# A change to a kernel

A Trainium2 kernel in raw Bass. Each change is traced through the code before it is run; then its result is given, and at the end why.

## The inputs

From the reference program:

~~~python
D_MODEL = 1024
BATCH = 1
SEQ = 256
DEPTH = 2
HEAD_DIM = 128
MOBA_HEADS = 4
RET_HEADS = 4
MOBA_BLOCK = 256
MOBA_TOPK = 3
MOBA_QCHUNK = 32
RET_CHUNK = 128
CONV_WIDTH = 3
PEER_HEADS = 8
PEER_NKEYS = 128
PEER_NEXPERTS = PEER_NKEYS * PEER_NKEYS
PEER_TOPK = 16
PEER_DKEY = 256
PEER_TOKCHUNK = 128
ROPE_THETA = 10000.0
EPS = 1e-6
N_EVEN = (DEPTH + 1) // 2
N_ODD = DEPTH // 2
MOBA_W = MOBA_HEADS * HEAD_DIM
RET_W = RET_HEADS * HEAD_DIM
EVEN_SPLITS = (MOBA_W, MOBA_W, MOBA_W, RET_W, RET_W, RET_W, RET_W)
EVEN_IN = sum(EVEN_SPLITS)
EVEN_OUT_IN = MOBA_W + RET_W
DEPTH_2 = 1
N_META = 16
BLOCK = 128
PAD_FRONT = BLOCK - N_META
HEAD_DIM_2 = 64
FOX_HEADS = 8
SWA_Q_HEADS = 8
SWA_KV_HEADS = 2
WINDOW = 128
N_BUCKETS = 32
MAX_DISTANCE = 128
D_FF = 2816
NEG = -1e30
FORGET_BIAS_INIT = 2.0
FOX_W = FOX_HEADS * HEAD_DIM_2
SWA_QW = SWA_Q_HEADS * HEAD_DIM_2
SWA_KVW = SWA_KV_HEADS * HEAD_DIM_2
D_IN = 3 * FOX_W + FOX_HEADS + SWA_QW + 2 * SWA_KVW + 2 * D_MODEL
def setup_inputs(seed=0):
    out = dict(first_inputs(seed))
    for name, value in second_inputs(seed + 1).items():
        if name != "x":
            out[name + "_2"] = value
    return out
def setup_inputs(seed=0):
    import zlib
    import numpy as np
    out = dict(_drawn_inputs(seed))
    spreads = {}
    factors = {'norm_ffn': 4.555,
     'forget_bias_2': 38.912,
     'fox_q_norm_2': 3.734,
     'fox_k_norm_2': 4.102,
     'swa_q_norm_2': 5.887,
     'swa_k_norm_2': 5.759,
     'swa_sinks_2': 8.0}
    for name, (base, spread) in spreads.items():
        noise = np.random.default_rng([zlib.crc32(name.encode()), seed]).standard_normal(out[name].shape)
        drawn = base * np.exp(spread * noise) if base else spread * noise
        out[name] = __import__('jax').numpy.asarray(drawn.astype(out[name].dtype))
    for name, factor in factors.items():
        out[name] = (out[name] * factor).astype(out[name].dtype)
    return out
~~~

## The kernel

This version passes the check below. Parts that the changes do not touch are left out, as marked.

~~~python
from contextlib import ExitStack
import numpy as np
import concourse.bass as bass
from concourse import mybir
ALU = mybir.AluOpType
ACT = mybir.ActivationFunctionType
AX = mybir.AxisListType
F32 = mybir.dt.float32
F32R = mybir.dt.float32r
F16 = mybir.dt.float16
U32 = mybir.dt.uint32
P = 128
D = 1024
K = D // P
S = 256
META = 16
# ... lines 17 to 19 left out
NT = S // P
# ... lines 21 to 23 left out
RING = 4
AHEAD = 2
HELD = 40
HALF = 64
NKEYS = 128
PH = 8
TOPK = 16
GATE_SCALE = 2.0 ** 15
CANDS = 4 * TOPK + 4 * (TOPK - 4)
CHUNKS = NKEYS
# ... lines 34 to 42 left out
for _j in range(1, 16):
# ... lines 44 to 62 left out
for _j in range(2, QK2):
    MIX_ITEMS += [("proj", _j), ("mean", _j - 1)]
# ... lines 65 to 68 left out
SEGMENTS = [("up", None, 0, 24), ("upcoef", None, 24, 16), ("pair", 0, 40, 40), ("pair", 40, 80, 8),
            ("down", 48, None, 16), ("upcoef", None, 88, 16), ("pair", 64, 104, 16), ("pair", 80, 120, 8),
            ("down", 88, None, 32), ("down", 120, None, 8)]
# ... lines 72 to 80 stand in the diff
          ("evenout", K)]
for _l in range(2):
    if _l == 1:
        STAGES += [("norm2", 1), ("odd", len(ODD_ITEMS)), ("oddout", K)]
    STAGES += [(f"norm{2 * _l + 1}", 1), (f"query{_l}", len(QUERY_ITEMS))]
    for _x, (_kind, _e, _h, _steps) in enumerate(SEGMENTS):
        if _x == 1:
            STAGES += [(f"turn{_l}", 2)]
# ... lines 89 to 93 left out
W0 = {}
_n = 0
for _name, _count in STAGES:
    W0[_name] = _n
    _n += _count
def plan_slots():
    slots, base = [], {}
    def linear(name, items, kinds, array, first=0):
        base[name] = len(slots)
        n = first
        for i, (kind, j) in enumerate(items):
# ... lines 105 to 110 left out
        base[name] = len(slots)
# ... lines 112 to 122 left out
        for x, (kind, e, h, steps) in enumerate(SEGMENTS):
# ... lines 124 to 134 left out
    for g in range(GATES):
        slots.append(("gate_in", g, D, ("gate", g)))
    base["branch"] = len(slots)
    for c in range(K):
        slots.append(("branch", c, D, ("item", W0["branch"] + 2 * c + 1)))
    out("mixout", "mix_out", [D])
    linear("ffn2", FFN_ITEMS, ("ffgate", "ffup"), "ffn2_in")
    out("ffn2out", "ffn2_out", ff_out)
    return slots, base
# ... lines 144 to 150 stand in the diff
for _name, _count in [("ident", P), ("rot", P), ("inv_d", P), ("inv_head", P), ("inv_half", P), ("iota", P),
                      ("causal", S), ("gains", 8 * K),
# ... lines 153 to 160 left out
        self.sem, self.n = sem, 0
    def up(self):
        self.n += 1
        return 1
def build(nc, a):
    with ExitStack() as ctx:
        def sb(name, shape, dt=F32):
            return ctx.enter_context(nc.sbuf_tensor(name, shape, dt))
# ... lines 169 to 178 left out
        desk = sb("desk", [P, 3 * 2 * (P + 4 * HALF)])
# ... lines 180 to 184 left out
        hot_second = [rows[:, b, 0:P, :] for b in range(3)] + [rstd[:, 0:2 * P].bitcast(F16).rearrange("p (e t) -> p e t", t=4)]
# ... lines 186 to 189 left out
        weighed = sb("weighed", [P, 2, 4, S], F32R)
        gate2 = [desk[:, 0:K * S].rearrange("p (k t) -> p k t", k=K), gate_b]
        picks = sb("picks", [P, 4, S], F16)
# ... lines 193 to 198 stand in the diff
        acc = ctx.enter_context(nc.psum_tensor("acc", [P, 4, 512], F32))
        work = ctx.enter_context(nc.psum_tensor("work", [P, 4, 512], F32))
# ... lines 201 to 203 left out
        ident, iota = cst("ident"), cst("iota")
# ... lines 205 to 208 left out
        def view(group, shape, arena=arena):
            n = int(np.prod(shape))
            at = used.get(group, 0)
            used[group] = at + n
            assert used[group] <= ARENA, group
            v = arena[:, at:at + n]
            names = "abcd"[:len(shape)]
            if len(shape) > 1:
                v = v.rearrange(f"p ({' '.join(names)}) -> p {' '.join(names)}",
                                **{x: s for x, s in zip(names[1:], shape[1:])})
            return v
# ... lines 220 to 234 left out
        u_pad = view("odd", [2, S + 2])
        y_tmp = view("odd", [2, 2, S])
# ... lines 237 to 255 stand in the diff
        coef = arena[:, HELD * S:].rearrange("p (t e) -> p t e", e=HALF)
        ff_hi, ff_lo = [view("ffn", [FC, TA], arena_parts) for _ in range(2)]
# ... lines 258 to 280 left out
        const_in, const2_in, keys_in = sem("const_in"), sem("const2_in"), sem("keys_in")
        landed = [sem(f"landed{r}") for r in range(RING)]
# ... lines 283 to 285 left out
        hi_ready, lo_ready = sem("hi_ready"), sem("lo_ready")
# ... lines 287 to 289 left out
        normed_ready, stream_ready = sem("normed_ready"), sem("stream_ready")
# ... lines 291 to 296 left out
        gate_diff_ready, gate_exp_ready, picks_ready = sem("gate_diff_ready"), sem("gate_exp_ready"), sem("picks_ready")
# ... lines 298 to 306 left out
        vec = Tally(sem("vec_step"))
# ... lines 308 to 322 left out
        def split_hi(act, n, i=0, slots=4, step=1):
            if n >= RING:
                act.wait_ge(*used_by_pe(n - RING, i, step))
            act.wait_ge(landed[n % RING], i * (16 * slots // RING) + 16 * (n // RING + 1))
            width = SLOTS[n][2]
            act.activation(ring_hi[:, n % RING, 0:width], ring[:, n % RING, 0:width], ACT.Copy).then_inc(hi_ready, 1)
        def split_lo(eng, n, i=0, slots=4):
            eng.wait_ge(hi_ready, i * slots + (n + 1))
            width = SLOTS[n][2]
            eng.tensor_tensor(ring_lo[:, n % RING, 0:width], ring[:, n % RING, 0:width], ring_hi[:, n % RING, 0:width].bitcast(F32), ALU.subtract).then_inc(lo_ready, 1)
# ... lines 333 to 346 left out
        def _(sp):
            def load(n):
                src, width = source(n)
                if n >= RING:
                    sp.wait_ge(lo_ready, n - RING + 1)
                sp.dma_start(ring[:, n % RING, 0:width], src).then_inc(landed[n % RING], 16)
            def expert_loads(l):
                for x, (kind, e, h, steps) in enumerate(SEGMENTS):
                    base, per = SLOT0[f"expert{l}.{x}"], 4 * SLOTS_OF[kind]
                    for q in range(per):
                        load(base + q)
                    with sp.Fori(0, steps // 4 - 1) as i:
                        for q in range(per, 2 * per):
                            n = base + q
                            array, index, _, _ = SLOTS[n]
                            sp.wait_ge(lo_ready, i * per + (n - RING + 1))
                            sp.dma_start(ring[:, n % RING, :], a[array][i * 4 + index]).then_inc(landed[n % RING], 16)
# ... lines 364 to 370 left out
            for l in range(2):
# ... lines 372 to 375 left out
                n += 2 * CHUNKS
# ... lines 377 to 381 left out
            sp.wait_ge(stored, 16)
        @block.gpsimd
# ... lines 384 to 396 stand in the diff
            pool.memset(forget[:, :, :], 0.0).then_inc(memset_done, 1)
            pool.wait_ge(memset_done, 3)
# ... lines 399 to 404 left out
            pool.wait_ge(lo_ready, HEAD_SLOTS[0])
# ... lines 406 to 408 left out
            pool.dma_start(a["scratch"].rearrange("q h d -> h q d"),
                           table_out[0:FOXH, :].unsqueeze(1).to_broadcast([FOXH, P, DTAB])).then_inc(table_stored, 16)
# ... lines 411 to 417 left out
        def _(pe):
# ... lines 419 to 426 left out
            def project(w, n, cols):
                width = cols.stop - cols.start
                wait_bank(pe, w)
                pe.wait_ge(lo_ready, n + 1)
# ... lines 431 to 433 left out
            def project_two(w, n, cols, norm):
# ... lines 435 to 437 left out
                pe.wait_ge(lo_ready, n + 2)
                for k in range(K):
                    pe.wait_ge(normed_ready, K * norm + k + 1)
# ... lines 441 to 444 left out
            def values(w, n, slots, tiles):
                wait_bank(pe, w)
                pe.wait_ge(lo_ready, n + slots)
# ... lines 448 to 475 left out
            def moba():
                w0 = W0["moba"]
                for i, (kind, u) in enumerate(MOBA_ITEMS):
# ... lines 479 to 489 left out
                    else:
                        h = u
                        for t in range(NT):
                            pe.wait_ge(*freed(w0 + MOBA_ITEMS.index(("turn", NT * h + t))))
# ... lines 494 to 497 left out
            def retention():
                w0, n = W0["ret"], SLOT0["ret"]
# ... lines 500 to 521 left out
            def linear(name, hi, lo, width, blocks=K):
                n = SLOT0[name]
                for c in range(K):
                    w = W0[name] + c
                    wait_bank(pe, w)
                    for k in range(blocks):
                        if k % K == 0:
                            pe.wait_ge(lo_ready, n + k // K + 1)
# ... lines 530 to 532 left out
            def peer(l):
                n = SLOT0[f"query{l}"]
                for i, (kind, j) in enumerate(QUERY_ITEMS):
                    w = W0[f"query{l}"] + i
                    if kind == "query":
# ... lines 538 to 540 left out
                            project(w, n, XS)
                        n += 1
                    else:
# ... lines 544 to 551 stand in the diff
                def up(n, w, i=0, slots=4, step=1, coef_item=None):
                    pe.wait_ge(bank_free[w % 4], i * step + w // 4)
                    pe.wait_ge(lo_ready, i * slots + (n + 1))
                    for k in range(K):
                        mm = product3(pe, work[:, w % 4, 0:S], n, k, normed_hi[:, k, XS], normed_lo[:, k, XS], k == 0, k == K - 1)
                        if coef_item is not None and k == K // 2 - 1:
                            coefficients(*coef_item, i)
                    mm.then_inc(bank_done[w % 4], 1)
                def down(n, e, i=0, slots=4):
                    pe.wait_ge(chunk_ready, i * 4 + (l * CHUNKS + e + 1))
                    pe.wait_ge(lo_ready, i * slots + (n + 1))
# ... lines 563 to 566 left out
                def coefficients(w, count, i=0, step=3):
                    pe.wait_ge(bank_free[w % 4], i * step + w // 4)
                    for b in range(2):
                        pe.wait_ge(hots_ready, i * 16 + (2 * count + b + 1))
                        for t in range(4):
                            y = 4 * b + t
                            for x in range(2):
                                at = (2 * count + b) % 4
                                mm = pe.matmul(work[:, w % 4, y * HALF:(y + 1) * HALF], hot_second[at][:, :, t], hot_gated[at][:, x, :, t], start=(x == 0), stop=(x == 1))
# ... lines 576 to 582 stand in the diff
                            pe.wait_ge(picks_ready, NT * l + t + 1)
# ... lines 584 to 593 stand in the diff
                            elif h is not None:
                                up(n, w0 + step * j, i, per, step)
                                n += 1
# ... lines 597 to 603 stand in the diff
                        with pe.Fori(0, (steps - head - tail) // 4) as i:
                            four(head, i)
                    if tail:
                        four(steps - tail, 0)
                    if kind == "upcoef":
                        built += S // 8
            def odd():
                project_two(W0["odd"], SLOT0["odd"], XS, 2)
# ... lines 612 to 619 left out
            def mix():
                w0, n = W0["mix"], SLOT0["mix"]
# ... lines 622 to 653 left out
            def half_gate(x, u):
# ... lines 655 to 657 left out
                if first:
                    if x and g % 2 == 0:
                        pe.wait_ge(gate_free, b + 1)
                    pe.wait_ge(lo_ready, n + 1)
# ... lines 662 to 665 left out
            def attend(name, n_before):
                w0 = W0[name]
# ... lines 668 to 671 left out
                for i, (kind, u) in enumerate(FOX_ITEMS):
                    w = w0 + i
                    h, t = u // NT, u % NT
                    keys = META + P * (t + 1)
# ... lines 676 to 693 left out
                    else:
# ... lines 695 to 699 left out
                        for t in range(NT):
                            keys = META + P * (t + 1)
# ... lines 702 to 750 left out
        def _(act):
# ... lines 752 to 774 left out
            def empty(w, dst, src, func=ACT.Copy):
                act.wait_ge(*done(w))
                act.activation(dst, src, func).then_inc(bank_free[w % 4], 1)
# ... lines 778 to 791 left out
            def softmax(items, w0, name, scores, n_before, width_of, turn_copy, beside=lambda u: None):
                for i, (kind, u) in enumerate(items):
                    w = w0 + i
                    if kind == "score":
                        act.wait_ge(scores_ready, n_before + u + 1)
                        row = scores[:, u % 4, 0:width_of(u)]
                        act.activation(row, row, ACT.Exp, bias=small[:, 8 + u % 4:9 + u % 4], accum_out=small[:, 12 + u % 4:13 + u % 4]).then_inc(exp_ready, 1)
# ... lines 799 to 801 left out
            def moba():
                w0 = W0["moba"]
                def turn_copy(w, u, i):
                    h, t = u // NT, u % NT
                    if h >= 2:
                        act.wait_ge(*done(w0 + MOBA_ITEMS.index(("mix", h - 2))))
# ... lines 808 to 824 left out
            def peer(l):
                n = SLOT0[f"query{l}"]
                for i, (kind, j) in enumerate(QUERY_ITEMS):
                    w = W0[f"query{l}"] + i
                    if kind == "query":
                        split_to(n)
# ... lines 831 to 840 stand in the diff
                        act.wait_ge(chunk_ready, i * 4 + (l * CHUNKS + h - HELD + 1))
                    else:
                        act.wait_ge(stream_ready, 2 * l + 1)
                    act.activation(hidden[:, bass.ds(i * 4 + h % HELD, 1), :].squeeze(1) if not isinstance(i, int) else hidden[:, h % HELD, :],
                                   work[:, w % 4, 0:S], ACT.Gelu).then_inc(bank_free[w % 4], 1)
                def store_coef(w, at, i=0, step=3):
# ... lines 847 to 854 stand in the diff
                            act.activation(gate_rest[:, t * P:(t + 1) * P], work[:, w % 4, 2 * P:3 * P], ACT.Copy, scale=GATE_SCALE)
                            act.activation(picks[:, 0:2, t * P:(t + 1) * P], work[:, w % 4, 0:2 * P].rearrange("p (x q) -> p x q", x=2), ACT.Copy).then_inc(bank_free[w % 4], 1)
                    w0, base, slots, step = W0[f"expert{l}.{x}"], SLOT0[f"expert{l}.{x}"], SLOTS_OF[kind], ITEMS_OF[kind]
                    if kind == "upcoef" and x > 1:
# ... lines 859 to 864 stand in the diff
                            if kind == "upcoef":
                                store_coef(w0 + step * j + 1, 16 * j, i)
                            if h is not None:
                                gelu(w0 + step * j, h + j, i, step)
                            if kind == "upcoef":
                                store_coef(w0 + step * j + 2, 16 * j + 8, i)
                    four(0, 0)
# ... lines 872 to 880 stand in the diff
                ahead[0] = SLOT0[f"expert{l}.{len(SEGMENTS) - 1}"] + SEGMENTS[-1][3] + AHEAD
            def odd():
                for i, (kind, c) in enumerate(ODD_ITEMS):
                    split_to(SLOT0["odd"] + i)
# ... lines 885 to 898 left out
            def mix():
                w0, n = W0["mix"], SLOT0["mix"]
                for i, (kind, j) in enumerate(MIX_ITEMS):
# ... lines 902 to 907 left out
                    if kind == "forget":
# ... lines 909 to 911 left out
                        act.activation(forget[0:FOXH, 3, :], forget[0:FOXH, 2, :], ACT.Exp, scale=-1.0).then_inc(own.sem, own.up())
                        act.wait_ge(own.sem, own.n)
                        act.activation(forget[0:FOXH, 4, :], forget[0:FOXH, 3, :], ACT.Ln, bias=1.0).then_inc(forget_out, 1)
                    elif kind == "proj":
# ... lines 916 to 919 left out
                        if j >= 2:
                            act.wait_ge(*done(w0 + MIX_ITEMS.index(("mean", j - 2))))
# ... lines 922 to 938 left out
            def attend(name, n_before):
                w0 = W0[name]
                fox = name == "fox"
                def turn_copy(w, u, i):
                    h, t = u // NT, u % NT
                    if h >= 2:
                        act.wait_ge(*done(w0 + FOX_ITEMS.index(("mix", h - 2))))
# ... lines 946 to 980 left out
        def _(dve):
            def step():
                dve.wait_ge(vec.sem, vec.n)
# ... lines 984 to 1027 left out
            def soft_rows(items, name, scores, n_before, addend, scale, width_of, sink, out, beside=lambda u: None):
                w0 = W0[name]
                normalised = [0]
                def normalise_to(last):
                    while normalised[0] <= last:
# ... lines 1033 to 1038 left out
                        dve.tensor_scalar(row, row, total, None, ALU.mult).then_inc(probs_ready, 1)
                        normalised[0] += 1
                for i, (kind, u) in enumerate(items):
# ... lines 1042 to 1044 left out
                    if kind == "score":
                        normalise_to(u - 2)
                        if u >= 4:
                            dve.wait_ge(*done(w0 + items.index(("turn", u - 4))))
                        dve.wait_ge(*done(w))
                        dve.scalar_tensor_tensor(row, work[:, w % 4, 0:n], scale, addend(u), ALU.mult, ALU.add).then_inc(bank_free[w % 4], 1)
# ... lines 1051 to 1058 left out
                        dve.tensor_reduce(small[:, 8 + u % 4:9 + u % 4], row, AX.X, ALU.max, negate=True).then_inc(scores_ready, 1)
# ... lines 1060 to 1065 left out
            def moba():
                def out(w, h):
# ... lines 1068 to 1070 left out
                    dve.wait_ge(*freed(W0["ret"] + RET_ITEMS.index(("gate", h))))
                    dve.tensor_tensor(ret1[:, h, :], ret1[:, h, :], silu1[:, h, :], ALU.mult).then_inc(vec.sem, vec.up())
# ... lines 1073 to 1076 left out
            def retention():
                n = SLOT0["ret"]
                for i, (kind, h) in enumerate(RET_ITEMS):
# ... lines 1080 to 1083 left out
                    elif kind == "mean":
# ... lines 1085 to 1087 left out
                        dve.tensor_tensor(ret1[:, h, :], ret1[:, h, :], retms[:, h, :], ALU.mult).then_inc(vec.sem, vec.up())
                        step()
                    elif kind == "inner":
# ... lines 1091 to 1093 left out
                        dve.tensor_tensor(inner1[:, h % 2, :], work[:, w % 4, 0:384], decay[:, h, :], ALU.mult).then_inc(vec.sem, vec.up())
# ... lines 1095 to 1097 left out
            def residual(name, n, cols, scale=1.0, slots=1):
                width = cols.stop - cols.start
                for c in range(K):
# ... lines 1101 to 1103 left out
                    dve.scalar_tensor_tensor(stream[:, c, cols], work[:, w % 4, 0:width], scale, stream[:, c, cols], ALU.mult, ALU.add).then_inc(bank_free[w % 4], 1)
# ... lines 1105 to 1107 left out
            def top16(dst, at, src, tmp, n):
                for r in range(n):
                    ins = dve.max(dst(r)[:, 0:8], src(r))
                ins.then_inc(vec.sem, vec.up())
                step()
                for r in range(n):
                    dve.max_index(at(r)[:, 0:8], dst(r)[:, 0:8], src(r))
                    ins = dve.match_replace(tmp(r), dst(r)[:, 0:8], src(r), -3.0e38)
                ins.then_inc(vec.sem, vec.up())
                step()
                for r in range(n):
                    ins = dve.max(dst(r)[:, 8:16], tmp(r))
                ins.then_inc(vec.sem, vec.up())
                step()
                for r in range(n):
# ... lines 1123 to 1137 stand in the diff
                        part_shape = [P, PH, rows, width]
                        dve.tensor_tensor(part, hp[:, :, 0, i0:i0 + rows].unsqueeze(3).to_broadcast(part_shape),
# ... lines 1140 to 1145 stand in the diff
                    step()
                    dve.tensor_copy(psum8[:, t, 1, :], top[:, :, 0]).then_inc(vec.sem, vec.up())
                    step()
                    dve.tensor_tensor(top, top, psum8[:, t, 1, :].unsqueeze(2).to_broadcast([P, PH, TOPK]), ALU.subtract).then_inc(gate_diff_ready, 1)
# ... lines 1150 to 1156 stand in the diff
                    step()
                    for x in range(2):
                        dve.scalar_tensor_tensor(pair_ab[:, 2 + x, :], pair_f[:, 2, :], float(TOPK), pair_ab[:, x, :], ALU.is_ge, ALU.mult).then_inc(vec.sem, vec.up())
                    step()
# ... lines 1161 to 1176 stand in the diff
                    dve.reciprocal(psum8[:, t, 0, :], psum8[:, t, 0, :]).then_inc(vec.sem, vec.up())
                    step()
                    dve.tensor_tensor(gate, gate, psum8[:, t, 0, :].unsqueeze(2).to_broadcast([P, PH, TOPK]), ALU.mult).then_inc(picks_ready, 1)
# ... lines 1180 to 1185 stand in the diff
                step()
                dve.tensor_tensor(picks[:, 3, :], gate_rest, picks[:, 2, :], ALU.subtract).then_inc(vec.sem, vec.up())
                step()
                c0 = l * CHUNKS
                def one_hots(count, tok, h0, w, i, pace=3):
                    for b in range(2):
                        if w is not None:
# ... lines 1193 to 1197 left out
                        at = (2 * count + b) % 4
                        first, second = hot_first[at], hot_second[at]
                        dve.tensor_tensor(first, keys4[:, h0:h0 + HALF, :], of(0, 1).to_broadcast([P, HALF, 4]), ALU.is_equal).then_inc(hots_used, 1)
                        dve.tensor_tensor(second, keys4[:, :, :], of(1, 1).to_broadcast([P, P, 4]), ALU.is_equal)
                        dve.wait_ge(hots_used, i * 16 + (2 * count + b + 1))
                        shape = [P, 2, HALF, 4]
                        dve.tensor_tensor(hot_gated[at], first.unsqueeze(1).to_broadcast(shape), of(2, 2).unsqueeze(2).to_broadcast(shape), ALU.mult).then_inc(hots_ready, 1)
                def weigh(e, i):
# ... lines 1206 to 1211 left out
                    at = 2 * (c0 + e)
                    dve.tensor_tensor(product[:, e % 2, :], hid, co, ALU.mult).then_inc(coef_read, 1)
                    dve.wait_ge(coef_read, i * 8 + (at + 1))
                    dve.tensor_copy(weighed[:, 0, e % 4, :], product[:, e % 2, :]).then_inc(coef_read, 1)
                    dve.wait_ge(coef_read, i * 8 + (at + 2))
                    dve.tensor_tensor(weighed[:, 1, e % 4, :], product[:, e % 2, :], weighed[:, 0, e % 4, :].bitcast(F32), ALU.subtract).then_inc(chunk_ready, 1)
                built = l * 2 * S // 8
                for x, (kind, e, h, steps) in enumerate(SEGMENTS):
                    if x == 0:
# ... lines 1221 to 1228 stand in the diff
                    if x in (2, 6):
                        for b in range(4):
                            dve.wait_ge(*freed(w0 - 4 + b))
                    elif kind == "upcoef" and (l or x > 1):
                        dve.wait_ge(chunk_ready, c0 + h0)
                    elif e is not None:
                        last = max(W0[f"expert{l}.{z}"] + (c - h2) * ITEMS_OF[kind2] for z, (kind2, _, h2, steps2) in enumerate(SEGMENTS)
                                   if h2 is not None for c in range(e, e + steps) if h2 <= c < h2 + steps2)
                        for b in range(4):
                            dve.wait_ge(*freed(last - b))
                    def four(at, i):
                        for j in range(at, at + 4):
                            if e is not None:
                                weigh(e + j, i)
                            for y in range(slots):
                                n = base + j * slots + lead + y
                                if kind != "upcoef" and n >= base + lead + (x == 4):
                                    split_lo(dve, n, i, 4 * slots)
                            if kind == "upcoef":
                                for y in range(2):
                                    if y:
                                        split_lo(dve, base + j + lead, i)
                                    w = w0 + pace * (j - 1) + 1 + y if j else None
                                    one_hots(built + 2 * j + y, 16 * j + 8 * y, h0, w, i)
# ... lines 1253 to 1258 left out
                dve.wait_ge(chunk_used, c0 + CHUNKS)
                for k in range(K):
                    dve.tensor_tensor(stream[:, k, XS], stream[:, k, XS], acc[:, k // 2, (k % 2) * S:(k % 2 + 1) * S], ALU.add).then_inc(stream_block, 1)
                dve.wait_ge(stream_block, K * (l + 1))
                dve.engine_nop().then_inc(stream_ready, 1)
            def odd():
# ... lines 1265 to 1268 left out
                for i, (kind, c) in enumerate(ODD_ITEMS):
# ... lines 1270 to 1272 left out
                    if kind == "value":
# ... lines 1274 to 1277 left out
                        dve.tensor_tensor(u_pad[:, b, 2:S + 2], work[:, w % 4, 0:S], cg[:, b, :], ALU.mult).then_inc(bank_free[w % 4], 1)
                        step()
                        dve.wait_ge(*freed(w))
                        dve.tensor_scalar(y_tmp[:, b, 0, :], u_pad[:, b, 0:S], conv[:, 0, c:c + 1], None, ALU.mult).then_inc(vec.sem, vec.up())
                        step()
                        dve.scalar_tensor_tensor(y_tmp[:, b, 1, :], u_pad[:, b, 1:S + 1], conv[:, 1, c:c + 1], y_tmp[:, b, 0, :], ALU.mult, ALU.add).then_inc(vec.sem, vec.up())
                        step()
                        dve.scalar_tensor_tensor(y_tmp[:, b, 0, :], u_pad[:, b, 2:S + 2], conv[:, 2, c:c + 1], y_tmp[:, b, 1, :], ALU.mult, ALU.add).then_inc(vec.sem, vec.up())
                        step()
                    elif kind == "bgate":
                        dve.wait_ge(*done(w))
                        dve.tensor_tensor(y_tmp[:, b, 1, :], work[:, w % 4, 0:S], y_tmp[:, b, 0, :], ALU.mult).then_inc(bank_free[w % 4], 1)
                        dve.wait_ge(*freed(w))
                        parts(c, slice(0, S), y_tmp[:, b, 1, :], zy_ready, z2_hi, z2_lo)
            def feed_forward(x, cols):
                width = cols.stop - cols.start
                for i, (kind, c) in enumerate(FFN_ITEMS):
                    split_to(SLOT0[f"ffn{x}"] + i)
                    if kind == "ffup":
# ... lines 1297 to 1299 left out
                        dve.tensor_tensor(ff_hid[:, c % 2, 0:width], work[:, w % 4, 0:width], ff_silu[:, c % 2, 0:width], ALU.mult).then_inc(bank_free[w % 4], 1)
                        dve.wait_ge(*freed(w))
                        parts(c, cols, ff_hid[:, c % 2, 0:width], ff_ready, ff_hi, ff_lo)
            def mix():
                w0, n = W0["mix"], SLOT0["mix"]
                dve.wait_ge(const2_in, 16 * 8)
                for i, (kind, j) in enumerate(MIX_ITEMS):
# ... lines 1307 to 1312 left out
                    if kind == "forget":
                        dve.wait_ge(*done(w))
                        dve.tensor_scalar(forget[0:FOXH, 1, :], work[0:FOXH, w % 4, 0:TA], small[0:FOXH, 4:5], None, ALU.add).then_inc(bank_free[w % 4], 1)
# ... lines 1316 to 1322 left out
                        dve.tensor_tensor_scan(forget[0:FOXH, 0, :], forget[0:FOXH, 6, :], forget[0:FOXH, 7, :], 0.0, ALU.add, ALU.add).then_inc(forget_ready, 1)
                    elif kind == "mean":
# ... lines 1325 to 1328 left out
                        dve.scalar_tensor_tensor(qk2[:, j, 0:width], qk2raw[:, j % 2, 0:width], cst("headgain")[:, j:j + 1], ms, ALU.mult, ALU.mult).then_inc(qk2_ready, 1)
# ... lines 1330 to 1351 left out
            def branch():
                for c in range(K):
# ... lines 1354 to 1357 left out
                    for x in range(2):
                        dve.wait_ge(*done(w + x))
                        dve.tensor_tensor(mix_t[:, b, x, :], work[:, (w + x) % 4, 0:S], gate2[x][:, c, :], ALU.mult).then_inc(bank_free[(w + x) % 4], 1)
                    for x in range(2):
                        dve.wait_ge(*freed(w + x))
                    dve.tensor_tensor(mix_y[:, b, :], mix_t[:, b, 0, :], mix_t[:, b, 1, :], ALU.add).then_inc(vec.sem, vec.up())
                    step()
# ... lines 1365 to 1370 stand in the diff
            dve.wait_ge(x_in, 16)
            norm(0, XS)
# ... lines 1373 to 1398 left out
def fixed_arrays():
# ... lines 1400 to 1407 left out
    c["iota"] = np.tile(np.arange(P, dtype=f), (P, 1))
# ... lines 1409 to 1492 left out
~~~

## The check

Each version is built for the chip and then run in the instruction-level simulator with its race detector on. The run must end, and the outputs must be finite and agree with the reference within bounds. A version can fail by a data race, a semaphore race, a deadlock, NaN or inf, wrong values, a read of memory that it has not written, or a refusal by the build. The simulator fills memory that was never written with NaN and refuses most reads of bytes that still belong to an earlier tile.

## Change 1, to the kernel above

~~~diff
--- before.py
+++ after.py
@@ -72,9 +72,9 @@
 QUERY_ITEMS = []
 for _j in range(16):
     QUERY_ITEMS.append(("query", _j))
-    if _j and _j % 4 == 0:
-        QUERY_ITEMS += [("score", (t, _j // 4 - 1)) for t in range(NT)]
-QUERY_ITEMS += [("score", (t, 3)) for t in range(NT)]
+    if _j and _j % 2 == 0:
+        QUERY_ITEMS += [("score", (t, _j // 2 - 1)) for t in range(NT)]
+QUERY_ITEMS += [("score", (t, PH - 1)) for t in range(NT)]
 ITEMS_OF = {"up": 1, "upcoef": 3, "pair": 1, "down": 0}
 SLOTS_OF = {"up": 1, "upcoef": 1, "pair": 2, "down": 1}
 STAGES = [("norm0", 1), ("even", len(EVEN_ITEMS)), ("ret", len(RET_ITEMS)), ("moba", len(MOBA_ITEMS)),
@@ -144,7 +144,8 @@
 SLOTS, SLOT0 = plan_slots()
 POOL_SLOTS = []
 for _l in range(2):
-    POOL_SLOTS.append(range(SLOT0[f"query{_l}"] + AHEAD, SLOT0[f"expert{_l}.1"] + 1))
+    _u = SLOT0[f"expert{_l}.0"]
+    POOL_SLOTS += [range(SLOT0[f"query{_l}"] + AHEAD, _u + 3), range(_u + 4, _u + 7), range(_u + 14, _u + 17)]
 HEAD_SLOTS = range(SLOT0["mix"] + AHEAD, SLOT0["mix"] + QK2)
 CONST = {}
 _n = 0
@@ -193,6 +194,7 @@
         gate_rest = rstd[:, 0:S]
         keys4 = sb("keys4", [P, NKEYS, 4], F16)
         small = sb("small", [P, 16])
+        ranks = sb("ranks", [P, TOPK, 4], F16)
         with nc.sbuf_tensor("arena", [P, ARENA], F32) as arena:
             pass
         arena_parts = sb("arena_parts", [P, ARENA], F32R)
@@ -237,19 +239,19 @@
         z2_hi, z2_lo = [view("odd", [K, S], arena_parts) for _ in range(2)]
         used["peer"] = HELD * S
         query = view("peer", [16, S])
-        sub = view("peer", [8, 512])
-        sub2 = view("peer", [512])
+        sub = view("peer", [PH, NT, 2, NKEYS])
+        sub2 = view("peer", [NT, 2, NKEYS])
         best = view("peer", [NT, 16, TOPK])
         best_at = view("peer", [NT, 16, TOPK])
-        best_f = view("peer", [NT, 16, TOPK])
+        best_f = view("peer", [NT * 16 * TOPK // 2]).bitcast(F16).rearrange("p (t x r h) -> p t x r h", t=NT, x=2, r=TOPK)
         cand = view("peer", [PH, TOPK * TOPK])
         cand2 = view("peer", [PH, TOPK * TOPK])
-        eq = cand.rearrange("p h (i r) -> p (h i) r", r=TOPK)
-        ev = cand2.rearrange("p h (i r) -> p (h i) r", r=TOPK)
+        rank_hot = cand.rearrange("p h n -> p (h n)")[:, 0:PH * TOPK * TOPK // 2].bitcast(F16).rearrange("p (r n) -> p r n", r=TOPK)
+        rank_key = cand.rearrange("p h n -> p (h n)")[:, PH * TOPK * TOPK // 2:].bitcast(F16).rearrange("p (r n) -> p r n", r=TOPK)
         pair = view("peer", [NT, PH * TOPK])
         pair_at = view("peer", [PH * TOPK])
         pair_ab = cand2.rearrange("p h n -> p (h n)")[:, 0:4 * PH * TOPK].rearrange("p (x k) -> p x k", x=4)
-        pair_f = view("peer", [4, PH * TOPK])
+        pair_f = view("peer", [4 * PH * TOPK // 2]).bitcast(F16).rearrange("p (x n) -> p x n", x=4)
         chosen = view("peer", [NT, 3, PH * TOPK])
         psum8 = view("peer", [NT, 2, PH])
         hidden = arena[:, 0:HELD * S].rearrange("p (h t) -> p h t", t=S)
@@ -384,13 +386,11 @@
         def _(pool):
             pool.memset(eps_col, EPS).then_inc(memset_done, 1)
             for x, slots in enumerate(POOL_SLOTS):
-                pool.wait_ge(normed_ready, K * (2 * x + 2))
-                pool.dma_start(desk[:, 0:16 * NKEYS], a[f"subkey{x}"]).then_inc(keys_in, 16)
+                if x % 3 == 0:
+                    pool.wait_ge(normed_ready, K * (2 * (x // 3) + 2))
+                    pool.dma_start(desk[:, 0:16 * NKEYS], a[f"subkey{x // 3}"]).then_inc(keys_in, 16)
                 pool.wait_ge(lo_ready, slots[0])
-                with pool.Fori(0, len(slots) // RING) as i:
-                    for q in range(RING):
-                        split_lo(pool, slots[q], i)
-                for n in slots[len(slots) - len(slots) % RING:]:
+                for n in slots:
                     split_lo(pool, n)
             pool.wait_ge(stream_ready, 5)
             pool.memset(table[:, :], NEG).then_inc(memset_done, 1)
@@ -544,8 +544,8 @@
                         t, g = j
                         wait_bank(pe, w)
                         pe.wait_ge(keys_in, 16 * (l + 1))
-                        for y in range(4):
-                            hp = 4 * g + y
+                        for y in range(2):
+                            hp = 2 * g + y
                             pe.wait_ge(*freed(W0[f"query{l}"] + QUERY_ITEMS.index(("query", hp))))
                             mm = pe.matmul(work[:, w % 4, y * P:(y + 1) * P], query[:, hp, t * P:(t + 1) * P], sub_keys[:, hp, :], start=True, stop=True)
                         mm.then_inc(bank_done[w % 4], 1)
@@ -576,7 +576,8 @@
                         mm.then_inc(*((hots_read, 1) if b == 0 else (bank_done[w % 4], 1)))
                 built = l * 2 * S // 8
                 for x, (kind, e, h, steps) in enumerate(SEGMENTS):
-                    if x == 1:
+                    w0, base, per, step = W0[f"expert{l}.{x}"], SLOT0[f"expert{l}.{x}"], 4 * SLOTS_OF[kind], ITEMS_OF[kind]
+                    def turn_picks():
                         for t in range(NT):
                             w = W0[f"turn{l}"] + t
                             wait_bank(pe, w)
@@ -584,10 +585,11 @@
                             for y in range(3):
                                 mm = pe.transpose(work[:, w % 4, y * P:(y + 1) * P], chosen[:, t, y, :], ident)
                             mm.then_inc(bank_done[w % 4], 1)
-                    w0, base, per, step = W0[f"expert{l}.{x}"], SLOT0[f"expert{l}.{x}"], 4 * SLOTS_OF[kind], ITEMS_OF[kind]
                     def four(at, i):
                         for j in range(at, at + 4):
                             n = base + j * SLOTS_OF[kind]
+                            if x == 0 and j == steps - 1:
+                                turn_picks()
                             if kind == "upcoef":
                                 up(n, w0 + step * j, i, per, step, (w0 + step * j + 1, built + 2 * j))
                                 coefficients(w0 + step * j + 2, built + 2 * j + 1, i)
@@ -597,7 +599,7 @@
                             if e is not None:
                                 down(n, e + j, i, per)
                     head = 4 if e == 0 else 0
-                    tail = 4 if e is not None and e + steps == CHUNKS else 0
+                    tail = 4 if x == 0 or e is not None and e + steps == CHUNKS else 0
                     if head:
                         four(0, 0)
                     if steps - head - tail:
@@ -831,10 +833,10 @@
                         n += 1
                         empty(w, query[:, j, :], work[:, w % 4, 0:S])
                     else:
-                        empty(w, sub[:, 4 * j[0] + j[1], :], work[:, w % 4, :])
+                        empty(w, sub[:, j[1], j[0], :, :], work[:, w % 4, 0:2 * NKEYS].rearrange("p (x e) -> p x e", x=2))
                 def gate_exp(t):
                     act.wait_ge(gate_diff_ready, NT * l + t + 1)
-                    act.activation(chosen[:, t, 2, :], pair[:, t, :], ACT.Exp).then_inc(gate_exp_ready, 1)
+                    act.activation(chosen[:, t, 2, :].rearrange("p (k h) -> p h k", h=PH), pair[:, t, :].rearrange("p (h k) -> p h k", k=TOPK), ACT.Exp).then_inc(gate_exp_ready, 1)
                 def gelu(w, h, i=0, step=1):
                     act.wait_ge(bank_done[w % 4], i * step + (w // 4 + 1))
                     if h >= HELD:
@@ -847,8 +849,7 @@
                     act.wait_ge(bank_done[w % 4], i * step + (w // 4 + 1))
                     act.activation(arena[:, bass.ds(i * (64 * HALF) + (HELD * S + at * HALF), 8 * HALF)], work[:, w % 4, :], ACT.Copy, scale=1.0 / GATE_SCALE).then_inc(bank_free[w % 4], 1)
                 for x, (kind, e, h, steps) in enumerate(SEGMENTS):
-                    if x == 1:
-                        gate_exp(1)
+                    def store_picks():
                         for t in range(NT):
                             w = W0[f"turn{l}"] + t
                             act.wait_ge(*done(w))
@@ -859,6 +860,8 @@
                         act.wait_ge(chunk_ready, l * CHUNKS + HALF)
                     def four(at, i):
                         for j in range(at, at + 4):
+                            if x == 0 and j == steps - 1:
+                                store_picks()
                             for y in range(slots):
                                 n = base + j * slots + AHEAD + y
                                 split_hi(act, n, i, 4 * slots, step)
@@ -872,9 +875,10 @@
                     if x == 0:
                         four(4, 0)
                         gate_exp(0)
-                        four(8, 0)
-                        with act.Fori(0, steps // 4 - 3) as i:
-                            four(12, i)
+                        for at in (8, 12, 16):
+                            four(at, 0)
+                        gate_exp(1)
+                        four(20, 0)
                     else:
                         with act.Fori(0, steps // 4 - 1) as i:
                             four(4, i)
@@ -1123,15 +1127,20 @@
                     ins = dve.max_index(at(r)[:, 8:16], dst(r)[:, 8:16], tmp(r))
                 return ins
             def choose(l):
+                u0 = SLOT0[f"expert{l}.0"]
+                def weights(n):
+                    if not any(n - 1 in r for r in POOL_SLOTS):
+                        dve.wait_ge(lo_ready, n)
+                    split_lo(dve, n)
                 u32 = lambda v: v.bitcast(U32)
-                for g in range(4):
+                for g in range(PH):
                     for t in range(NT):
                         dve.wait_ge(*freed(W0[f"query{l}"] + QUERY_ITEMS.index(("score", (t, g)))))
-                        top16(lambda r: best[:, t, 4 * g + r, :], lambda r: u32(best_at[:, t, 4 * g + r, :]),
-                              lambda r: sub[:, 4 * t + g, r * P:(r + 1) * P], lambda r: sub2[:, r * P:(r + 1) * P], 4).then_inc(vec.sem, vec.up())
-                        step()
+                    top16(lambda r: best[:, r // 2, 2 * g + r % 2, :], lambda r: u32(best_at[:, r // 2, 2 * g + r % 2, :]),
+                          lambda r: sub[:, g, r // 2, r % 2, :], lambda r: sub2[:, r // 2, r % 2, :], 4).then_inc(vec.sem, vec.up())
+                    step()
                 for t in range(NT):
-                    dve.tensor_copy(best_f[:, t, :, :], u32(best_at[:, t, :, :])).then_inc(vec.sem, vec.up())
+                    dve.tensor_copy(best_f[:, t, :, :, :], u32(best_at[:, t, :, :]).rearrange("p (h x) r -> p x r h", x=2)).then_inc(vec.sem, vec.up())
                     hp = best[:, t, :, :].rearrange("p (h x) k -> p h x k", x=2)
                     for lo, i0, rows, width in ((0, 0, 4, TOPK), (4 * TOPK, 4, TOPK - 4, 4)):
                         part = cand[:, :, lo:lo + rows * width].rearrange("p h (i j) -> p h i j", j=width)
@@ -1140,6 +1149,8 @@
                                           hp[:, :, 1, 0:width].unsqueeze(2).to_broadcast(part_shape), ALU.add).then_inc(vec.sem, vec.up())
                     shape = [P, PH, TOPK, TOPK]
                     step()
+                    weights(u0 + (3, 13)[t])
+                    left = iter(range(u0 + (7, 17)[t], u0 + (13, 24)[t]))
                     top = pair[:, t, :].rearrange("p (h k) -> p h k", k=TOPK)
                     at = pair_at.rearrange("p (h k) -> p h k", k=TOPK)
                     top16(lambda r: top[:, r, :], lambda r: u32(at[:, r, :]), lambda r: cand[:, r, 0:CANDS], lambda r: cand2[:, r, 0:CANDS], PH).then_inc(vec.sem, vec.up())
@@ -1150,7 +1161,8 @@
                     for y, (op, amount) in enumerate(((ALU.logical_shift_right, 4), (ALU.bitwise_and, TOPK - 1), (ALU.logical_shift_right, 2), (ALU.bitwise_and, 3))):
                         dve.tensor_scalar(u32(pair_ab[:, y, :]), u32(pair_at), amount, None, op).then_inc(vec.sem, vec.up())
                     step()
-                    dve.tensor_copy(pair_f[:, :, :], u32(pair_ab[:, :, :])).then_inc(vec.sem, vec.up())
+                    weights(next(left))
+                    dve.tensor_copy(pair_f.rearrange("p x (k h) -> p x k h", h=PH), u32(pair_ab[:, :, :]).rearrange("p x (h k) -> p x k h", h=PH)).then_inc(vec.sem, vec.up())
                     step()
                     dve.scalar_tensor_tensor(pair_ab[:, 0, :], pair_f[:, 2, :], 4.0 - TOPK, pair_f[:, 0, :], ALU.add, ALU.subtract).then_inc(vec.sem, vec.up())
                     dve.tensor_tensor(pair_ab[:, 1, :], pair_f[:, 3, :], pair_f[:, 1, :], ALU.subtract).then_inc(vec.sem, vec.up())
@@ -1161,16 +1173,25 @@
                     dve.tensor_tensor(pair_f[:, 0:2, :], pair_f[:, 0:2, :], pair_ab[:, 2:4, :], ALU.add).then_inc(vec.sem, vec.up())
                     step()
                     for x in range(2):
-                        ranks = iota[:, 0:TOPK].unsqueeze(1).to_broadcast([P, PH * TOPK, TOPK])
-                        dve.tensor_tensor(eq[:, :, :], pair_f[:, x, :].unsqueeze(2).to_broadcast([P, PH * TOPK, TOPK]), ranks, ALU.is_equal).then_inc(vec.sem, vec.up())
+                        shape = [P, TOPK, PH * TOPK // 4, 4]
+                        dve.tensor_tensor(rank_hot.rearrange("p r (n f) -> p r n f", f=4), pair_f[:, x, :].rearrange("p (n f) -> p n f", f=4).unsqueeze(1).to_broadcast(shape),
+                                          ranks[:, :, :].unsqueeze(2).to_broadcast(shape), ALU.is_equal).then_inc(vec.sem, vec.up())
                         step()
-                        keys = best_f[:, t, :, :].rearrange("p (h x) k -> p h x k", x=2)[:, :, x, :]
-                        dve.tensor_tensor(ev[:, :, :].rearrange("p (h k) r -> p h k r", k=TOPK), eq[:, :, :].rearrange("p (h k) r -> p h k r", k=TOPK),
-                                          keys.unsqueeze(2).to_broadcast(shape), ALU.mult).then_inc(vec.sem, vec.up())
+                        weights(next(left))
+                        shape = [P, TOPK, TOPK, PH]
+                        dve.tensor_tensor(rank_key.rearrange("p r (k h) -> p r k h", h=PH), rank_hot.rearrange("p r (k h) -> p r k h", h=PH),
+                                          best_f[:, t, x, :, :].unsqueeze(2).to_broadcast(shape), ALU.mult).then_inc(vec.sem, vec.up())
                         step()
-                        dve.tensor_reduce(chosen[:, t, x, :], ev[:, :, :], AX.X, ALU.add).then_inc(vec.sem, vec.up())
+                        if t or not x:
+                            weights(next(left))
+                        for n in (8, 4, 2):
+                            dve.tensor_tensor(rank_key[:, 0:n, :], rank_key[:, 0:n, :], rank_key[:, n:2 * n, :], ALU.add).then_inc(vec.sem, vec.up())
+                            step()
+                        dve.tensor_tensor(chosen[:, t, x, :], rank_key[:, 0, :], rank_key[:, 1, :], ALU.add).then_inc(vec.sem, vec.up())
                         step()
-                    gate = chosen[:, t, 2, :].rearrange("p (h k) -> p h k", k=TOPK)
+                        if t or not x:
+                            weights(next(left))
+                    gate = chosen[:, t, 2, :].rearrange("p (k h) -> p h k", h=PH)
                     dve.wait_ge(gate_exp_ready, NT * l + t + 1)
                     dve.tensor_reduce(psum8[:, t, 0, :], gate, AX.X, ALU.add).then_inc(vec.sem, vec.up())
                     step()
@@ -1180,6 +1201,7 @@
             def peer(l):
                 split_to(SLOT0[f"query{l}"])
                 choose(l)
+                split_lo(dve, SLOT0[f"expert{l}.1"])
                 for t in range(NT):
                     dve.wait_ge(*freed(W0[f"turn{l}"] + t))
                 dve.tensor_copy(picks[:, 2, :], gate_rest).then_inc(vec.sem, vec.up())
@@ -1221,8 +1243,6 @@
                         continue
                     w0, base, slots, pace = W0[f"expert{l}.{x}"], SLOT0[f"expert{l}.{x}"], SLOTS_OF[kind], ITEMS_OF[kind]
                     h0 = 0 if x == 1 else HALF
-                    if x == 1:
-                        dve.wait_ge(lo_ready, base + 1)
                     lead = 1 if x in (1, 4, 5) else AHEAD
                     if x in (2, 6):
                         split_lo(dve, base + 1)
@@ -1365,6 +1385,7 @@
                     parts(c, XS, mix_y[:, b, :], branch_ready)
             dve.wait_ge(const_in, 16)
             dve.tensor_copy(keys4[:, :, :], iota.unsqueeze(2).to_broadcast([P, NKEYS, 4]))
+            dve.tensor_copy(ranks[:, :, :], iota[:, 0:TOPK].unsqueeze(2).to_broadcast([P, TOPK, 4]))
             for x in normed_parts:
                 dve.memset(x[:, K * TA:].bitcast(F32), 0.0)
             split_to(-1)
~~~

### Trace

1. Hunks, in order.
 - QUERY_ITEMS: scores now come per head pair, `(t, 0..7)`, after every second query.
 - POOL_SLOTS: with u = SLOT0["expert{l}.0"], three ranges per layer: up to u+2, u+4..u+6, u+14..u+16.
 - New SBUF `ranks` [P,16,4] F16.
 - Views: `sub`, `sub2`, `best_f`, `rank_hot`, `rank_key`, `pair_f` are reshaped, partly to F16.
 - gpsimd: one subkey DMA per three ranges, `wait_ge(lo_ready, slots[0])`, then a plain loop.
 - PE: two score matmuls per item; `turn_picks` moves to j == 23 of segment 0, with tail 4.
 - ACT: `empty` into the new `sub`, permuted `gate_exp`, `store_picks` at j == 23, and an unrolled segment 0.
 - DVE: `weights(n)` splits slots inside `choose`; top16 runs per g; rank selection is in F16; one split of expert.1's first slot is added, and the x == 1 wait on `lo_ready` goes.
 - `ranks` is filled after `const_in`.

2. Scores. Queries 0..15: after query 2 come (0,0) and (1,0), after query 14 come (t,6), and at the end (t,7). That is 16 score items. PE for g uses queries 2g and 2g+1, both issued earlier, and waits on their `freed`. The matmuls fill columns 0..255 of a bank, and ACT copies `0:2 * NKEYS` to `sub[:, g, t, :, :]`. The 256 elements match.

3. top16. For one g, r = 0..3 gives t = r//2 and half r%2. Row `2 * g + r % 2` of `best` agrees with `hp = 2 * g + y`. DVE waits for the scores of both t before the four reads. `sub2` has 4*128 elements, as before.

4. F16 shapes. `best_f`: 2*16*16/2 = 256 words hold 512 halves = 2*2*16*8. `cand` has 2048 words; `rank_hot` takes 1024 words = 2048 halves = 16*128, and `rank_key` takes the other 1024. `pair_f`: 256 words hold 512 halves = 4*128. Indices up to 127 are exact in F16. The tree folds 16 rows by 8, 4, 2 and a last add, and only one row is nonzero, so the sums stay exact. Can the in-place add mix rows? It writes 0:n and reads 0:n and n:2n, with a `step()` between levels; the rows read from n on are not written.

5. Is the order (k h) used throughout? `pair_f` is written as `(k h)`, `rank_key` multiplies `best_f[r, h]` broadcast over k, and `gate_exp` writes `chosen[:, t, 2, :]` as `(k h)`. All three picks share one order, so the sum over picks is unchanged.

6. `ranks`: one DVE copy after `const_in`, no increment of its own. The first read in `choose` follows many later `step()` waits on DVE increments, so completion is covered by then.

7. Who splits each slot? Layer 0, numbers relative to u. Pool: ..2, 4, 5, 6, 14, 15, 16. DVE at t = 0: `weights(u0 + (3, 13)[t])` gives 3, and `left` = 7..12, six slots. The calls on `left` at t = 0 are:
 - before the `pair_f` copy: 7;
 - x = 0 after `rank_hot`: 8; `if t or not x` true: 9; after `chosen`, true: 10;
 - x = 1 after `rank_hot`: 11; both `if t or not x` are false (t = 0, x = 1).
 The count is five, so slot 12 is not taken.

8. Could another line take slot 12? The Pool ranges skip it. At t = 1 `left` is rebuilt as 17..23 and uses seven calls (1 + 3 + 3), which fits exactly. The unchanged lines between these hunks are printed and hold no `weights`. `split_to(SLOT0["query"])` runs before `choose` at a query slot, and the last split is expert.1's slot, 24. Nothing printed splits u+12.

9. Consequence. At t = 1 DVE reaches `weights(u0 + 13)`. Slot 12 is in no Pool range, so `dve.wait_ge(lo_ready, n)` asks for u+13. The increments made are one per slot 0..u+11, which is u+12. Pool's next range waits for `lo_ready` >= u+14 before its own split. PE's `up(u+12)` waits for u+13. ACT may pass the earlier chunks, but `gelu` of chunk 12 needs that PE item. SP only loads. No queue can add the missing increment, so DVE, Pool, PE and ACT stop. Even without DVE's wait, one more increment gives u+13 and Pool still lacks u+14.

10. The handover from Pool to DVE. For n = u+3, n-1 = u+2 is in a Pool range, so the `not any(...)` test is false and no `lo_ready` wait is made. The same holds for u+7 and u+17; the wait is made only after DVE's own slots. `split_lo` waits for `hi_ready`, which through ACT proves chunk 0 done (lo_ready >= u+1), not Pool's slots u+1 and u+2. DVE's increment is thus unordered with Pool's last ones. PE's wait for u+2 or u+3 could be met by either engine, leaving a semaphore race beside the missing slot. DVE reaches u+3 after eight groups of top16, so Pool has probably finished by then.

11. Remaining order, slot 12 aside. ACT's `gate_exp(1)` after j = 19 needs slots 17..19; DVE issues 17 after `gate_diff_ready` and 18, 19 before its wait for `gate_exp_ready`, so that cycle closes. `turn_picks` at j = 23 needs `picks_ready` for t = 1; DVE has split 23 before that point, and ACT reaches `split_hi` of 23 at j = 21. For t = 0, `gate_exp(0)` after j = 7 needs slot 7, issued after `gate_diff_ready`, which is also fine.

12. Weighing. The omitted slot u+12 stops the kernel on every schedule, at DVE's wait for `lo_ready` >= u+13. The inverted handover test is a possible semaphore race that comes earlier in program order but depends on how strictly unordered increments are judged. The forecast is a hang, with the semaphore race as the second candidate.

Verdict before the run: it deadlocks (chance of passing: 3 in 100).

### Result

The version failed with a semaphore race.

~~~text
SemaphoreRace: DVE (I-20152) increments semaphore 121:lo_ready from 55 to 56 and is not ordered after SP (I-26658)'s wait for it >= 54, which can be met by Pool (I-1866) (incremented it to 54) and also by this update: on hardware the wait may pass after either.
~~~

## Trying a fix

Step 10 found it: with u = 52, DVE's 55 to 56 is slot u+3, unordered after Pool's 54 (u+1) and SP's wait (load 57). Dropping `not` puts DVE's wait exactly after Pool's slots. Steps 7 to 9's missing u+12 needs one more call too.

~~~diff
--- before.py
+++ after.py
@@ -1130,5 +1130,5 @@
                 u0 = SLOT0[f"expert{l}.0"]
                 def weights(n):
-                    if not any(n - 1 in r for r in POOL_SLOTS):
+                    if any(n - 1 in r for r in POOL_SLOTS):
                         dve.wait_ge(lo_ready, n)
                     split_lo(dve, n)
@@ -1183,6 +1183,5 @@
                                           best_f[:, t, x, :, :].unsqueeze(2).to_broadcast(shape), ALU.mult).then_inc(vec.sem, vec.up())
                         step()
-                        if t or not x:
-                            weights(next(left))
+                        weights(next(left))
                         for n in (8, 4, 2):
                             dve.tensor_tensor(rank_key[:, 0:n, :], rank_key[:, 0:n, :], rank_key[:, n:2 * n, :], ALU.add).then_inc(vec.sem, vec.up())
~~~

DVE now waits for Pool's last increment before slots u+3, u+7 and u+17; Pool already waits before its own ranges. Six calls at t = 0 take slots 7 to 12, and seven at t = 1 take 17 to 23. Slot 12's high part comes at ACT's j = 10, which needs slots only up to 9 and no later gate result, so no new cycle shows. The remaining risk is a fault in left-out lines or in the reshaped F16 views. Chance of passing: 84 in 100.

The patched version passed the check.

The run confirms that both hunks together pass; neither was tested alone, and the patched version was not run on a chip. The first hunk cures the race: DVE waits only at its three takeovers from Pool. The second restores the split of u+12. The patch undoes no part of the change. That u is 52 was inferred from the message's counts, since the lines that fix `SLOT0` are left out.

## Why change 1 failed

The deciding rule comes from the message: a wait for a count must not be one that either of two engines' unordered increments can meet. An increment that the wait did not count is safe when it is ordered after the wait, or after the increments that the wait counted; here DVE's was ordered after neither. Before change 1, `dve.wait_ge(lo_ready, base + 1)` guarded the handover.

A chip could be harmed: slots 53 and 57 share ring slot 1, so SP could overwrite data that Pool has yet to split. No printed line orders DVE's increment for slot 55 after Pool's split of 53.

The missing split has its own rule: a slot that no engine splits leaves every later count one short.

The trace in hindsight. Step 12 made the wrong choice. It ranked the missing slot first because it "stops the kernel on every schedule" and treated the race as doubtful. Step 10 had already quoted the inverted test and found the increment unordered. A race detector judges missing order, not likely timing, and the handover at u+3 comes long before the stop at u+13.

Step 10 named PE's waits but never SP's `sp.wait_ge(lo_ready, i * per + (n - RING + 1))`, which the message reports. Its bound of u+1 holds.

The count in steps 7 to 9 holds. The hang it predicts was not run, because the race ended the run first.

To carry over. When the splits behind one counting semaphore pass from one engine to another, check each wait that does not count the new engine's first increment but that this increment could help to meet: the increment must be ordered after that wait, or after the old engine's increments that the wait counts. A wait for the old engine's last count before the first increment is one way to get this. If both orders are missing, rank the race ahead of any hang later in the program, however likely the timing makes the right order.
